# A change to a kernel

A Trainium2 kernel in raw Bass. Each change is traced through the code before it is run; then its result is given, and at the end why.

## The inputs

From the reference program:

~~~python
D_MODEL = 1024
BATCH = 1
SEQ = 1024
DEPTH = 1
DEC_BATCH = 8
DEC_SEQ = 4
PAST_LEN = 2048
PAGE_SIZE = 128
NORM_EPS = 1e-6
SSD_D_INNER = D_MODEL
SSD_HEAD_DIM = 64
SSD_N_HEADS = SSD_D_INNER // SSD_HEAD_DIM
SSD_N_GROUPS = 4
SSD_D_STATE = 128
SSD_CONV = 4
SSD_CHUNK = 128
SSD_CONV_DIM = SSD_D_INNER + 2 * SSD_N_GROUPS * SSD_D_STATE
ATT_WINDOWS = (128, 512, 2048)
ATT_DILATIONS = (1, 4, 16)
ATT_N_GROUPS = 3
ATT_HEADS = 8
ATT_HEAD_DIM = 64
ATT_WIDTH = ATT_HEADS * ATT_HEAD_DIM
ROPE_DIM = ATT_HEAD_DIM // 4
ROPE_THETA = 500000.0
MEM_LEN = 256
MEM_HEADS = 4
MEM_HEAD_DIM = 128
MEM_WIDTH = MEM_HEADS * MEM_HEAD_DIM
N_BRANCHES = 3
IN_SIZES = (SSD_D_INNER, SSD_CONV_DIM, SSD_N_HEADS, ATT_N_GROUPS * 3 * ATT_WIDTH, ATT_WIDTH, MEM_WIDTH, MEM_WIDTH, N_BRANCHES * D_MODEL)
D_IN_PROJ = sum(IN_SIZES)
NEG_INF = -1e30
kernel_name = 'hybrid_ssd_dilated_attn_decoder_step'
~~~

The reference program's inputs, by name, type and shape:

~~~text
x_prompt: float32 [1, 1024, 1024]
x_sample: float32 [8, 4, 1024]
mem_prompt: float32 [1, 256, 1024]
cache_win128_kv: float32 [8, 128, 2, 8, 64]
cache_win512_kv: float32 [8, 512, 2, 8, 64]
cache_win2048_kv: float32 [8, 2048, 2, 8, 64]
cache_mem_kv: float32 [8, 256, 2, 4, 128]
state_conv: float32 [8, 3, 2048]
state_ssm: float32 [8, 16, 64, 128]
norm_in_w: float32 [1024]
w_in: float32 [1024, 12304]
conv_w: float32 [4, 2048]
conv_b: float32 [2048]
dt_bias: float32 [16]
a_log: float32 [16]
d_skip: float32 [16]
ssd_norm_w: float32 [1024]
mem_norm_w: float32 [1024]
w_mem_kv: float32 [1024, 1024]
w_br_ssd: float32 [1024, 1024]
w_br_att: float32 [512, 1024]
w_br_mem: float32 [512, 1024]
w_out: float32 [1024, 1024]
norm_f_w: float32 [1024]
~~~

## The kernel

This version passes the check below. Parts that the changes do not touch are left out, as marked.

~~~python
from contextlib import ExitStack
import numpy as np
import concourse.bass as bass
from concourse import mybir
F32 = mybir.dt.float32
F32R = mybir.dt.float32r
ALU = mybir.AluOpType
ACT = mybir.ActivationFunctionType
AX = mybir.AxisListType.X
P = 128
D = 1024
KT8 = D // P
SEQ = 1024
NB = SEQ // P
BS, TS = 8, 4
NS = BS * TS
TOK = SEQ + NS
MEM = 256
HEADS, HD = 8, 64
AW = HEADS * HD
MH, MD = 4, 128
GROUPS = ((128, 1), (512, 4), (2048, 16))
NG = len(GROUPS)
# ... lines 24 to 33 left out
CW = 256
THIRD = TOK // 3
# ... lines 36 to 38 left out
NFT = 48
FT_XBC, FT_GATE, FT_QMEM, FT_ZMEM = 0, 16, 40, 44
def constants():
    i = np.arange(P)
    ident = (i[:, None] == i[None, :]).astype(np.float32)
# ... lines 44 to 66 left out
    new = []
# ... lines 68 to 80 left out
    at, offset = {}, 0
    for name, a in parts.items():
        at[name] = (offset, offset + a.shape[1])
        offset += a.shape[1]
    return np.ascontiguousarray(np.concatenate(list(parts.values()), 1), dtype=np.float32), at
CONST, CONST_AT = constants()
# ... lines 87 to 91 left out
PASSES = ((1, 4),)
# ... lines 93 to 95 left out
def plan():
# ... lines 97 to 121 left out
    units = []
# ... lines 123 to 184 left out
    for g in range(NG):
        for h in range(2):
            qkv = [chunk(k, (g, h), "w_in", C_QKV + g * 3 * AW + j * AW + CW * h) for j, k in enumerate("qkv")]
# ... lines 188 to 203 left out
    def gate_steps(k):
        steps = []
        for n in take(k):
            steps += [[s] for s in project(n) + [("split", n)]]
        return steps
    steps = gate_steps(N_SAMPLE_FILL)
    side = [[]] * 7
# ... lines 211 to 218 stand in the diff
        weight += 1
        if weight >= 4:
            side.append(group)
            group, weight = [], 0
    side += [group + [("skey", len(sets))], [("ssoft", 0)], [], [], [("ssoft", 1)], [], [], [("ssoft", 2)], [], []]
    sval = []
    for n in range(len(values)):
# ... lines 226 to 228 left out
    side += [sum(sval[i:i + 8], []) for i in range(0, len(sval), 8)]
    sched += spread(side, steps)
    steps = gate_steps(1)
    for i, x in enumerate([[("sod", 15)], [("soT", 5)], [("sout", 2)], [], [("ssd_setup",)], [("tail",)], [("ssd_dA",)]]):
        sched += x + steps[i]
    core = []
# ... lines 235 to 273 left out
    for s in [s for s in sched if s[0] == "split" and ("low", s[1]) not in sched]:
        i = sched.index(s)
        later = [k for k in range(i + 1, min(i + 16, len(sched))) if sched[k][0] == "pv" or sched[k][0] == "ssd" and sched[k][2] == 3]
        at = (later[0] if later else i) + 1
        sched.insert(at + (sched[at][0] == "turn" if at < len(sched) else 0), ("low", s[1]))
    return chunks, sched, units, sets, values, part_end
def build_program(nc, io, outs):
    chunks, sched, units, sets, values, part_end = plan()
# ... lines 282 to 333 left out
    o_use, o_count = {}, 0
# ... lines 335 to 355 left out
    with ExitStack() as ctx:
        def sem(name):
            return ctx.enter_context(nc.semaphore(name))
        def sb(stack, name, shape, dt=F32):
            return stack.enter_context(nc.sbuf_tensor(name, shape, dt))
        def dram(name, shape):
            return nc.dram_tensor(name, shape, F32, kind="Internal").ap()
        featT = dram("feat_T", [NFT, P, TOK])
        zrow = dram("z_rows", [TOK, D])
        zarow = dram("z_att_rows", [TOK, AW])
        qkv_s = dram("qkv_sample", [2, NS, NG * 3 * AW])
# ... lines 367 to 370 left out
        bank = [ctx.enter_context(nc.psum_tensor(f"bank{i}", [P, 512], F32)) for i in range(8)]
        con = sb(ctx, "con", [P, NCONST])
        def table(name):
            a, b = CONST_AT[name]
            return con[:, a:b]
# ... lines 376 to 423 left out
        area = ExitStack()
# ... lines 425 to 430 left out
        Vm = sb(area, "Vm", [P, 2, MH * MD])
        area.close()
        area = ExitStack()
        qmem = sb(area, "qmem", [P, MH, TOK])
        zmem = sb(area, "zmem", [P, MH, TOK])
        sb(area, "below_fraw_b", [P, 11 * D - 2 * MH * TOK])
        fraw_b = sb(area, "fraw_b", [P, 3 + SEQ + BS * (TS + 3)])
        area.close()
        area = ExitStack()
        QT = sb(area, "QT", [P, 4, SEQ])
        KTt = sb(area, "KT", [P, 4, SEQ])
        V = sb(area, "V", [P, NB, AW])
        area.close()
        area = ExitStack()
        mo = sb(area, "mo", [P, 2, NG, OROW])
        mz = sb(area, "mz", [P, 2, AW])
        macc = sb(area, "macc", [P, 2, AW])
        mtmp = sb(area, "mtmp", [P, AW])
        mst = sb(area, "mst", [P, 2, AW])
        mw = sb(area, "mw", [P, 128])
        area.close()
        NRING = 6
        area = ExitStack()
        sumrow = sb(area, "sumrow", [P, NG * 256 + 2 * NG * (P + NS)])
# ... lines 455 to 473 stand in the diff
        sb(area, "above_v_low", [P, NG * 256 + 2 * NG * (P + NS) + 2 * P - 3 * AW])
        v_high = sb(area, "v_high", [P, 4, AW], F32R)
        sb(area, "above_v_high", [P, 128 + 4 * AW + NS + 8 * NS + AW])
        vS_r = sb(area, "vS_r", [NG * NS, 3, AW], F32R)
        area.close()
        area = ExitStack()
# ... lines 480 to 492 left out
        area = ExitStack()
# ... lines 494 to 499 left out
        area = ExitStack()
# ... lines 501 to 514 left out
        sTn = obuf[0:NS, :, :].rearrange("p a c -> p (a c)")[:, 0:NG * 256].rearrange("p (g n) -> p g n", g=NG)
# ... lines 516 to 549 left out
        s_ptA = sem("s_ptA")
        s_ptD = sem("s_ptD")
        s_pv = sem("s_pv")
        s_o = sem("s_o")
# ... lines 554 to 583 left out
        def perm_out(i, dst):
            old, new = PASSES[i]
# ... lines 586 to 588 left out
        def perm_in(i, src):
            old, new = PASSES[i]
# ... lines 591 to 593 left out
        def third_parts(u, j):
            lo, hi = THIRD * j, THIRD * j + THIRD
# ... lines 596 to 609 left out
        def qz_stored(eng):
            for j in range(2):
                eng.wait_ge(s_fst[j], 16 * n_qz // 2)
# ... lines 613 to 696 left out
        s_mgd = sem("s_mgd")
        s_mge = sem("s_mge")
        s_mgl = [sem(f"s_mgl{i}") for i in range(2)]
        s_mgm = sem("s_mgm")
        s_mgs = [sem(f"s_mgs{i}") for i in range(2)]
        s_mgt = sem("s_mgt")
# ... lines 703 to 712 left out
        s_add = sem("s_add")
# ... lines 714 to 719 left out
        s_qsh = sem("s_qsh")
        s_qsl = sem("s_qsl")
# ... lines 722 to 731 left out
        s_snc = sem("s_snc")
        s_snp = sem("s_snp")
        s_so = sem("s_so")
        s_sost = sem("s_sost")
        s_sp = sem("s_sp")
        s_spz = sem("s_spz")
        s_sqc = sem("s_sqc")
        s_sqt = sem("s_sqt")
# ... lines 740 to 848 left out
        def merge_free(eng):
            eng.wait_ge(s_pv, len(units))
        def late_free(eng):
            eng.wait_ge(s_sost, 32 * (NG + 1))
# ... lines 853 to 859 left out
        def _(sp):
# ... lines 861 to 863 left out
            def load_gate(ft, br):
                sp.dma_start(gate1[:, br, :], featT[FT_GATE + 8 * (br + 1) + ft]).then_inc(s_g1[br], 16)
            for s in sched:
# ... lines 867 to 880 left out
                elif s[0] in ("load0", "split"):
# ... lines 882 to 886 left out
                    for i, src in enumerate(wsrc(n)):
                        sp.dma_start(w_raw[:, 4 * i:4 * i + 4, :], src).then_inc(s_w, 16)
                elif s[0] == "merge":
                    b = s[1]
                    if b == 0:
                        wait_row_stores(sp, s)
                        sp.wait_ge(s_pv, len(units))
                    if b >= 2:
                        sp.wait_ge(s_mgd, b - 1)
# ... lines 896 to 928 stand in the diff
                            sp.wait_ge(s_km, key_prod[old][0] + 1)
                        elif old < len(sets):
                            sp.wait_ge(s_skt, turn_no[old] + 1)
                        else:
                            sp.wait_ge(s_vl, old - len(sets) + 2)
                    if kind == "mem":
                        src = io["cache_mem_kv"][b, P * g:P * g + P, kv].rearrange("n h d -> n (h d)")
# ... lines 936 to 940 left out
                    sp.dma_start(kvring[:, q % NRING, :], src).then_inc(s_kv[q % NRING], 16)
# ... lines 942 to 971 left out
                elif s[0] == "p2" and s[3] == 0:
# ... lines 973 to 979 left out
                    sp.dma_start(gate2[:, :], featT[FT_GATE + ft]).then_inc(s_g2, 16)
                    sp.dma_start(acc2[:, :], accT[ft]).then_inc(s_g2, 16)
                elif s == ("ssd", 0, 0) or s[0] == "ssd" and s[2] == 3 and s[1] < NB:
# ... lines 983 to 987 left out
                    if c < NB:
                        sp.dma_start(xc[:, :, :], featT[0:16, :, P * c:P * c + P].rearrange("f p n -> p f n")).then_inc(s_xc, 16)
                    else:
                        sp.dma_start(xcs, featT[0:16, :, SEQ:].rearrange("f p n -> p f n")).then_inc(s_xc, 16)
# ... lines 992 to 1009 left out
                elif s[0] == "out":
# ... lines 1011 to 1017 left out
                    c0 = CW * chunks[n][1]
# ... lines 1019 to 1022 left out
        def _(pool):
# ... lines 1024 to 1031 left out
            for s in sched:
                if s[0] == "tok":
# ... lines 1034 to 1045 left out
                    else:
# ... lines 1047 to 1055 left out
                        if kind == "mk":
                            pool.dma_start(outs[5].rearrange("a t s h d -> (a t) s (h d)")[P * t:P * t + P, 0, CW * detail:CW * detail + CW], row).then_inc(st, 16)
# ... lines 1058 to 1062 left out
                        elif t == NB:
                            g, half = detail
                            j = "qkv".index(kind)
                            c0 = (g * 3 + j) * AW + CW * half
                            pool.dma_start(qkv_s.rearrange("a n c -> (a n) c")[:, c0:c0 + CW], row[0:2 * NS, :]).then_inc(st, 16)
# ... lines 1068 to 1071 left out
                elif s[0] == "feat" and s[3] == 2:
# ... lines 1073 to 1075 left out
                    if is_conv[(s[1], s[2])]:
                        c = conv_no[(s[1], s[2])]
                        fraw = fraw_of(c)
                        pool.dma_start(tailT[ft, :, 0:3], fraw[:, SEQ:SEQ + 3]).then_inc(s_tail[c % 2], 16)
                        pool.dma_start(tailT[ft, :, 3:35].rearrange("p (b t) -> p b t", t=TS),
                                       fraw[:, 3 + SEQ:].rearrange("p (b t) -> p b t", t=TS + 3)[:, :, 3:]).then_inc(s_tail[c % 2], 16)
                    elif ft >= FT_QMEM:
                        pool.dma_start(featT[ft, :, SEQ:], kept(ft)[:, SEQ:]).then_inc(s_fst[k % 2], 16)
                    else:
                        pool.dma_start(featT[ft], fstage[:, k % 2, :]).then_inc(s_fst[k % 2], 16)
                elif s[0] == "silu":
                    k = feat_no[(s[1], s[2])]
                    pool.wait_ge(s_silu, conv_no[(s[1], s[2])] + 1)
                    pool.dma_start(featT[chunks[s[1]][1] + s[2]], fstage[:, k % 2, :]).then_inc(s_fst[k % 2], 16)
                elif s[0] == "pv":
                    a = s[1]
                    u = units[a]
                    o = o_use[a]
                    if u[0] == "mem":
                        pool.wait_ge(s_o, o + 1)
                        pool.dma_start(yT[12:16, :, P * u[1]:P * u[1] + P].rearrange("h p n -> p h n"),
                                       obuf[:, o % 2, 0:512].rearrange("p (h n) -> p h n", h=MH)).then_inc(s_ost[o % 2], 16)
                    else:
                        pool.wait_ge(s_o, o + 1)
# ... lines 1100 to 1105 left out
                        else:
                            dsts = [(0, P, cols.rearrange("(i r) c -> r i c", r=8)[b])]
                        for p0, np_, dst in dsts:
                            pool.dma_start(dst, obuf[p0:p0 + np_, o % 2, 0:HROW]).then_inc(s_ost[o % 2], 16)
                elif s[0] == "mturn":
                    b = s[1]
                    pool.wait_ge(s_mge, b + 1)
# ... lines 1113 to 1123 stand in the diff
                    for i in range(2):
                        pool.dma_start(yT[8 + 4 * i:12 + 4 * i, :, SEQ:].rearrange("h p n -> p h n"), ysam[:, i, :, :]).then_inc(s_sost, 16)
                elif s[0] == "p1" and s[3] == 1 and s[4] == 2:
                    ft = chunks[s[1]][1] + s[2]
                    pool.wait_ge(s_p1, ft + 1)
                    pool.dma_start(accT[ft], acc_of(ft)[:, :]).then_inc(s_p1st[ft % 2], 16)
                elif s[0] == "ssd" and s[2] == 0:
# ... lines 1131 to 1138 left out
                    nc.gpsimd.tensor_tensor(skip[0:m, :].rearrange("p (h d) -> p h d", h=SH), xtok[0:m, :].rearrange("p (h d) -> p h d", h=SH),
                                            hrow[0:m, 2, :].unsqueeze(2).broadcast_to([m, SH, SP]), ALU.mult).then_inc(s_pool, 1)
# ... lines 1141 to 1164 left out
                elif s[0] == "tail":
                    pool.wait_ge(s_tle, 4)
                    pool.dma_start(outs[6][0], Lflat[0:3, :]).then_inc(s_tls, 16)
                    for b in range(BS):
                        pool.dma_start(outs[11][b], Lflat[4 + 4 * b:7 + 4 * b, :]).then_inc(s_tls, 16)
                elif s[0] == "out" and chunks[s[1]][1] == 3:
                    t = s[2]
                    pool.wait_ge(s_xn, n_norm + NB + 1 + t + 1)
                    if t < NB:
                        pool.dma_start(outs[0][0, P * t:P * t + P], orows[:, t, :]).then_inc(s_y, 16)
                    else:
                        pool.dma_start(outs[1].rearrange("b t d -> (b t) d"), orows[0:NS, t, :]).then_inc(s_y, 16)
# ... lines 1177 to 1184 left out
        def _(act):
            nchain = [0]
            def link(ins):
                nchain[0] += 1
                ins.then_inc(s_act, 1)
                act.wait_ge(s_act, nchain[0])
            def split_hi(n):
# ... lines 1192 to 1194 left out
                act.activation(w_hi[:, n % 2, :, :], w_raw[:, :, :], ACT.Copy).then_inc(s_whi, 1)
            def value_hi(n):
# ... lines 1197 to 1200 left out
                act.activation(v_hi(n), kvring[:, q % NRING, :], ACT.Copy).then_inc(s_vh, 1)
            for s in sched:
# ... lines 1203 to 1214 left out
                elif s[0] == "norm_h":
# ... lines 1216 to 1218 left out
                    for q in range(2):
                        src = bank[3 + 2 * (i % 2) + q][:, :].rearrange("p (k n) -> p k n", k=4)[:, :, 0:m]
                        act.activation(norm_dst(i, True, q), src, ACT.Copy).then_inc(s_hhi, 1)
# ... lines 1222 to 1225 left out
                elif s[0] == "dt_w":
                    act.wait_ge(s_par, 32)
                    act.activation(wdt[:, :, 0, :], wdt_raw[:, :, :], ACT.Copy).then_inc(s_dte, 1)
# ... lines 1229 to 1238 left out
                elif s[0] == "mem_out" or s[0] == "tok" and chunks[s[1]][0] not in ("mk", "mv"):
# ... lines 1240 to 1248 left out
                    elif kind == "v" and t < NB:
                        g, half = detail
                        dst = V[:, t, CW * half:CW * half + CW]
                        if t == 0:
                            if (g, half) == (0, 0):
                                act.wait_ge(s_o, n_mem)
# ... lines 1255 to 1267 left out
                elif s[0] == "feat":
# ... lines 1269 to 1287 left out
                    if conv:
                        fraw = fraw_of(conv_no[(n, f)])
                        if j < 2:
                            act.activation(fraw[:, 3 + THIRD * j:3 + THIRD * j + THIRD], psum, ACT.Copy).then_inc(s_pjev, 1)
                        else:
                            k0 = SEQ - 2 * THIRD
                            act.activation(fraw[:, 3 + 2 * THIRD:3 + SEQ], psum[:, 0:k0], ACT.Copy)
                            act.activation(fraw[:, 3 + SEQ:].rearrange("p (b t) -> p b t", t=TS + 3)[:, :, 3:],
                                           psum[:, k0:].rearrange("p (b t) -> p b t", t=TS), ACT.Copy).then_inc(s_pjev, 1)
# ... lines 1297 to 1302 left out
                elif s[0] == "perm":
# ... lines 1304 to 1309 left out
                    for j, (dst, src) in enumerate(perm_pairs(hTw, 0, 6, fwide[:, 0, :])):
# ... lines 1311 to 1313 left out
                        act.activation(dst[:, SEQ:], src[:, SEQ:], ACT.Copy).then_inc(s_prmh, 1)
# ... lines 1315 to 1333 left out
                elif s[0] == "ptrans":
# ... lines 1335 to 1339 left out
                    act.activation(softT[:, a % 2, 0:2, 0:kb, :],
                                   bank[5][:, 0:2 * kb * P].rearrange("p (h k n) -> p h k n", h=2, k=kb), ACT.Copy).then_inc(s_ptA, 1)
                elif s[0] == "merge":
                    b = s[1]
                    act.wait_ge(s_mgm, b + 1)
                    act.activation(mw[:, 32:56], mw[:, 0:24], ACT.Exp, scale=HD ** -0.5).then_inc(s_mgx, 1)
                elif s[0] == "mturn":
                    b = s[1]
                    act.wait_ge(s_mgt, b + 1)
                    if b >= 2:
# ... lines 1350 to 1365 stand in the diff
                    if v >= 2:
                        act.wait_ge(s_sks, v - 1)
                    act.activation(kset[:, v % 2, :, :], bank[5 + v % 2][:, :].rearrange("p (i n) -> p i n", i=4), ACT.Copy).then_inc(s_skA, 1)
                elif s == ("ssoft", 0):
                    act.wait_ge(s_sks, n_turns)
                    act.activation(sT[:, 0, :], bank[7][:, 256:512], ACT.Copy)
                    act.activation(mS, bank[7][:, 0:256], ACT.Copy).then_inc(s_sa, 1)
                    act.activation(vS_r[:, 1, :], vS[:, 0, :], ACT.Copy).then_inc(s_vh, 1)
# ... lines 1374 to 1382 left out
                elif s == ("ssoft", 2):
                    for half in range(2):
# ... lines 1385 to 1388 left out
                        hb = slice(4 * half, 4 * half + 4)
# ... lines 1390 to 1396 left out
                    act.activation(mP[:, :, :, 0:16], bank[7][:, 256:512].rearrange("p (k b r) -> p k b r", k=2, b=BS), ACT.Copy).then_inc(s_sc5, 1)
# ... lines 1398 to 1415 left out
                elif s[0] == "ya":
# ... lines 1417 to 1420 left out
                    act.activation(yAh[:, k, :], ya_slot(k), ACT.Copy).then_inc(s_yah, 1)
                elif s[0] == "yb":
                    k = s[1]
                    at = k % 3
                    act.wait_ge(s_kv[at], kv_loads(at) + 16 * len(range(at, KT8, 3)) + 16 * (k // 3 + 1))
                    if k == 6:
                        act.wait_ge(s_p1st[0], 16 * KT8 // 2)
                    act.activation(yBh[:, k, :], yb_slot(k), ACT.Copy).then_inc(s_yah, 1)
                elif s[0] == "ssd":
                    _, c, q = s
                    m = P if c < NB else NS
                    if q == 0:
# ... lines 1433 to 1439 left out
                        act.activation(xtok[0:m, 512:D], bank[4][0:m, :], ACT.Copy).then_inc(s_dxt, 1)
                        act.wait_ge(s_db, c + 1)
                        act.activation(btok[0:m, :], bank[5][0:m, :], ACT.Copy).then_inc(s_dbt, 1)
# ... lines 1443 to 1514 left out
        def _(dve):
            nchain = [0]
            def link(ins):
                nchain[0] += 1
                ins.then_inc(s_dve, 1)
                dve.wait_ge(s_dve, nchain[0])
# ... lines 1521 to 1530 left out
            def sum_heads(x):
                g, tok = where[x]
# ... lines 1533 to 1537 left out
            for s in sched:
# ... lines 1539 to 1577 left out
                elif s[0] == "tok" and chunks[s[1]][0] in ("q", "k"):
# ... lines 1579 to 1583 left out
                    at = 3 * NB if t == NB else g * NB + t
# ... lines 1585 to 1628 left out
                elif s[0] == "feat" and s[3] == 2 and is_conv[(s[1], s[2])]:
# ... lines 1630 to 1639 left out
                    for tap in range(CONV):
# ... lines 1641 to 1649 left out
                        else:
                            dve.scalar_tensor_tensor(y, x, wcol, y, ALU.mult, ALU.add)
                            dve.scalar_tensor_tensor(ys, xs, wcol, ys, ALU.mult, ALU.add).then_inc(s_conv, 1)
                elif s[0] == "scores":
# ... lines 1654 to 1660 left out
                    for j in range(2):
# ... lines 1662 to 1665 left out
                        else:
                            c0 = CONST_AT[mask][0]
                            ins = dve.tensor_tensor(dst, src, con[:, c0:c0 + w].unsqueeze(1).broadcast_to([P, 2, w]), ALU.add)
                        ins.then_inc(s_msk if j else s_msk3, 1)
                elif s[0] == "softmax":
# ... lines 1671 to 1688 left out
                    if u[0] == "mem":
                        dve.wait_ge(s_exp, a + 1)
                        link(dve.reciprocal(mstat[:, slot, 8:12], mstat[:, slot, 0:4]))
                        dve.tensor_tensor(soft[:, slot, :, :], soft[:, slot, :, :],
                                          mstat[:, slot, 8:12].unsqueeze(2).broadcast_to([P, 4, CW]), ALU.mult).then_inc(s_pn, 1)
                elif s[0] == "ptrans":
# ... lines 1695 to 1699 left out
                    dve.tensor_copy(softT[:, a % 2, 2:4, 0:kb, :],
                                    bank[6][:, 0:2 * kb * P].rearrange("p (h k n) -> p h k n", h=2, k=kb)).then_inc(s_ptD, 1)
                elif s[0] == "pv":
# ... lines 1703 to 1705 left out
                    if u[0] == "mem":
# ... lines 1707 to 1710 left out
                        dve.tensor_tensor(obuf[:, o % 2, 0:512].rearrange("p (h n) -> p h n", h=MH),
                                          bank[7][:, :].rearrange("p (h n) -> p h n", h=MH),
                                          zmem[:, :, P * t:P * t + P], ALU.mult).then_inc(s_o, 1)
                    else:
                        dve.wait_ge(s_pv, a + 1)
                        dve.wait_ge(s_exp, a + 1)
                        dve.tensor_copy(obuf[:, o % 2, 0:CW], bank[7][:, 0:CW]).then_inc(s_o, 1)
                elif s[0] == "merge":
# ... lines 1719 to 1727 left out
                    e = mw[:, 32:56].rearrange("p (g h) -> p g h", g=NG)
                    le = mw[:, 64:88].rearrange("p (g h) -> p g h", g=NG)
# ... lines 1730 to 1732 left out
                    dve.tensor_tensor(gfh(mw[:, 0:24]), top, fh(mm).unsqueeze(1).broadcast_to([P, NG, 2, HH]), ALU.subtract).then_inc(s_mgm, 1)
                    dve.wait_ge(s_mgx, b + 1)
                    link(dve.tensor_tensor(gfh(mw[:, 64:88]), tot, gfh(mw[:, 32:56]), ALU.mult))
                    link(dve.tensor_tensor(r, le[:, 0, :], le[:, 1, :], ALU.add))
                    link(dve.tensor_tensor(r, r, le[:, 2, :], ALU.add))
                    link(dve.reciprocal(r, r))
                    link(dve.tensor_tensor(le, e, r.unsqueeze(1).broadcast_to([P, NG, HEADS]), ALU.mult))
                    if b >= 2:
                        dve.wait_ge(s_mgt, b - 1)
                    acc = macc[:, sl, :].rearrange("p (f h d) -> p f h d", f=2, h=HH)
                    tmp = mtmp[:, :].rearrange("p (f h d) -> p f h d", f=2, h=HH)
                    for g in range(NG):
                        o = halves[:, g, :, 0:CW].rearrange("p f (h d) -> p f h d", h=HH)
                        w = fh(le[:, g, :]).unsqueeze(3).broadcast_to([P, 2, HH, HD])
                        if g == 0:
                            link(dve.tensor_tensor(acc, o, w, ALU.mult))
                        else:
                            link(dve.tensor_tensor(tmp, o, w, ALU.mult))
# ... lines 1751 to 1775 stand in the diff
                    dve.wait_ge(s_kv[n % NRING], 16 * (n // NRING + 1))
                    dve.wait_ge(s_qb, x + 1)
                    if x >= 2:
                        dve.wait_ge(s_kr, x - 1)
                    dve.tensor_tensor(prod[:, x % 2, :], kvring[:, n % NRING, :], bank[3 + x % 4][:, :], ALU.mult).then_inc(s_km, 1)
                    if x >= 1:
                        sum_heads(x - 1)
                    if x == n_prods - 1:
                        sum_heads(x)
                        dve.tensor_copy(pm_late[:, :], zero_col.broadcast_to([P, 4 * AW]))
# ... lines 1786 to 1791 left out
                elif s == ("ssoft", 0):
                    a, b_ = CONST_AT["old"]
                    n0 = CONST_AT["new"][0]
                    dve.wait_ge(s_sks, n_turns)
                    dve.wait_ge(s_kr, n_prods)
                    dve.tensor_copy(turned_r[:, :], zero_col.broadcast_to([P, 4 * AW])).then_inc(s_kr, 1)
                    for half in range(2):
# ... lines 1799 to 1803 left out
                        new = bank[3 + half][:, 384:480].rearrange("p (g n) -> p g n", g=NG)
# ... lines 1805 to 1825 left out
                elif s == ("ssoft", 2):
                    dve.wait_ge(s_vh, 1)
                    dve.tensor_tensor(vS_r[:, 2, :], vS[:, 0, :], vS_r[:, 1, :].bitcast(F32), ALU.subtract).then_inc(s_vl, 1)
# ... lines 1829 to 1841 left out
                    dve.tensor_tensor(mP[:, :, :, 16:32], bank[7][:, 256:512].rearrange("p (k b r) -> p k b r", k=2, b=BS),
                                      mP[:, :, :, 0:16].bitcast(F32), ALU.subtract).then_inc(s_sc6, 1)
# ... lines 1844 to 1847 left out
                elif s[0] == "sod":
                    x = s[1]
                    y = turned_with(x)
                    nh, name, n, at = (HEADS, "head_att", 64, x % 2) if x < BS else (MH, "head_mem", 32, x % 4)
# ... lines 1852 to 1857 left out
                    dve.tensor_tensor(odiag[y % 2][n * at:n * at + n, :].rearrange("p (h d) -> p h d", h=nh),
                                      part_bank(x)[0:n, :].rearrange("p (h d) -> p h d", h=nh),
                                      table(name)[0:n, :].unsqueeze(2).broadcast_to([n, nh, AW // nh]), ALU.mult).then_inc(s_od, 1)
                elif s == ("sout", 2):
                    dve.wait_ge(s_oT, 6)
                    dve.wait_ge(s_spz, 16 * 9)
# ... lines 1864 to 1872 left out
                elif s[0] == "ssd_setup":
# ... lines 1874 to 1882 left out
                    dve.tensor_scalar(sc[:, 7, :], sc[:, 9, :], 1.0, None, ALU.add).then_inc(s_s0, 1)
# ... lines 1884 to 2053 left out
                elif s[0] == "out":
# ... lines 2055 to 2059 left out
                    c0 = CW * chunks[n][1]
# ... lines 2061 to 2070 left out
        def _(pe):
            ident = table("ident")
# ... lines 2073 to 2112 left out
            for s in sched:
# ... lines 2114 to 2144 left out
                elif s[0] in ("tok", "feat"):
# ... lines 2146 to 2157 left out
                    hi, lo = (lambda k: place_hi(u, k)), (lambda k: place_lo(u, k))
# ... lines 2159 to 2188 left out
                elif s[0] == "turn":
# ... lines 2190 to 2193 left out
                    if kind == "mk":
                        pe.wait_ge(s_pjev, proj[("tok", n, 1)] + 1)
                    else:
                        pe.wait_ge(s_rope, roped[("tok", n, t)] + 1)
# ... lines 2198 to 2201 left out
                    for i in range(4 if kind == "mk" else 2):
                        at = (c + i // 2) % 4
                        ins = pe.transpose(bank[7 if kind == "mk" else 3][:, P * i:P * i + P], rows[:, at, P * (i % 2):P * (i % 2) + P], ident)
                    ins.then_inc(s_turn, 1)
                elif s[0] == "scores":
# ... lines 2207 to 2211 left out
                    if u[0] == "mem":
                        t = u[1]
                        if a == 0:
                            pe.wait_ge(s_pjev, max(v for x, v in proj.items() if x[0] == "feat" and chunks[x[1]][1] >= FT_QMEM) + 1)
# ... lines 2216 to 2229 left out
                elif s[0] == "ptrans":
# ... lines 2231 to 2236 left out
                    if a >= 1:
                        pe.wait_ge(s_ptA, a)
                        pe.wait_ge(s_ptD, a)
                    for h in range(4):
                        for k in range(kb):
                            c0 = ((h % 2) * kb + k) * P
                            ins = pe.transpose(bank[5 + h // 2][:, c0:c0 + P], soft[:, a % 2, h, P * k:P * k + P], ident)
                    ins.then_inc(s_pt, 1)
                elif s[0] == "pv":
# ... lines 2246 to 2249 left out
                    pe.wait_ge(s_ptA, a + 1)
                    pe.wait_ge(s_ptD, a + 1)
                    if o >= 1:
                        pe.wait_ge(s_o, o)
# ... lines 2254 to 2260 left out
                    else:
# ... lines 2262 to 2264 left out
                        for h in range(4):
                            c0 = (4 * half + h) * HD
                            for k in range(kb):
                                ins = pe.matmul(bank[7][:, HD * h:HD * h + HD], softT[:, a % 2, h, k, :],
                                                V[:, b0 + k, c0:c0 + HD], start=(k == 0), stop=(k == kb - 1))
                    ins.then_inc(s_pv, 1)
                elif s[0] == "mturn":
                    b = s[1]
                    if b == 0:
                        pe.wait_ge(s_msk, len(units))
                    if b >= 2:
                        pe.wait_ge(s_mge, b - 1)
                    pe.wait_ge(s_mgd, b + 1)
                    for i in range(4):
# ... lines 2279 to 2313 stand in the diff
                    v = turn_no.get(n, n_turns)
                    if n < len(sets):
# ... lines 2316 to 2322 stand in the diff
                        for i in range(4):
                            ins = pe.transpose(bank[5 + v % 2][:, P * i:P * i + P], kvring[:, n % NRING, P * i:P * i + P], ident)
                        ins.then_inc(s_skt, 1)
                    if v >= 1:
                        w = v - 1
                        kind, b, g, t = sets[turn_set[w]]
                        keys_evicted(pe, w)
                        for i in range(4):
                            if kind == "att":
                                out = bank[7][:, 256:512].rearrange("p (n h) -> p n h", h=HEADS)[:, TS * b:TS * b + TS, 2 * i:2 * i + 2]
                                ins = pe.matmul(out, kset[:, w % 2, i, :], qbd[:, 0, i, TS * b:TS * b + TS, :], start=True, stop=True)
                            else:
                                out = bank[7][:, P * g:P * g + P].rearrange("p (b t h) -> p b t h", t=TS, h=MH)[:, b, :, i]
                                ins = pe.matmul(out, kset[:, w % 2, i, :], mq[:, i, TS * b:TS * b + TS], start=True, stop=True)
                        ins.then_inc(s_sks, 1)
                elif s == ("ssoft", 0):
                    pe.wait_ge(s_sa, 1)
                    pe.wait_ge(s_kr, n_prods)
                    for half in range(2):
                        for g in range(NG):
                            pe.transpose(bank[3 + half][:, P * g:P * g + P], sT[:, g, P * half:P * half + P], ident)
                            ins = pe.transpose(bank[3 + half][:, 384 + NS * g:384 + NS * g + NS], sTn[:, g, P * half:P * half + P], ident[0:NS, 0:NS])
# ... lines 2345 to 2348 left out
                elif s == ("ssoft", 2):
                    for half in range(2):
# ... lines 2351 to 2353 left out
                        pe.transpose(bank[3 + half][0:NG * NS, 0:P], srow[:, half, NG * P:], ident).then_inc(s_sb, 1)
# ... lines 2355 to 2383 left out
                elif s[0] == "soT":
                    x = s[1]
                    pe.wait_ge(s_od, last_part(x) + 1)
                    tok = table("tok_att" if x < BS // 2 else "tok_mem")
                    w = NS // 4 if x < BS // 2 else NS // 2
                    c0 = 32 * x if x < BS // 2 else 128 + 64 * (x - BS // 2)
# ... lines 2390 to 2408 left out
                elif s[0] in ("p1", "p2", "out"):
# ... lines 2410 to 2426 left out
                    if s[0] == "out":
                        t = s[2]
                        m = P if t < NB else NS
                        c0 = P * t
# ... lines 2431 to 2554 left out
OUTS = [(1, SEQ, D), (BS, TS, D), (1, 128, 2, HEADS, HD), (1, 512, 2, HEADS, HD), (1, SEQ, 2, HEADS, HD),
        (1, MEM, 2, MH, MD), (1, CONV - 1, CD), (1, SH, SP, SN), (BS, TS, 2, HEADS, HD), (BS, TS, 2, HEADS, HD),
        (BS, TS, 2, HEADS, HD), (BS, CONV - 1, CD), (BS, SH, SP, SN)]
def kernel(**inputs):
# ... lines 2559 to 2565 left out
    outs = [nc.dram_tensor(f"out_{i}", shape, F32, kind="ExternalOutput").ap() for i, shape in enumerate(OUTS)]
# ... lines 2567 to 2569 left out
~~~

## The check

Each version is built for the chip and then run in the instruction-level simulator with its race detector on. The run must end, and the outputs must be finite and agree with the reference within bounds. A version can fail by a data race, a semaphore race, a deadlock, NaN or inf, wrong values, a read of memory that it has not written, or a refusal by the build. The simulator fills memory that was never written with NaN and refuses most reads of bytes that still belong to an earlier tile.

## Change 1, to the kernel above

~~~diff
--- before.py
+++ after.py
@@ -211,8 +211,7 @@
     for b in range(NB):
         side += [[("merge", b)], [], [("mturn", b - 1)] if b else [], []]
     side += [[("mturn", NB - 1)]]
-    for g in range(NG):
-        side += [[("sprep", g)], []]
+    side += [[("sprep", 0)], [], [("sscore", 0)], []]
     group, weight = [], 0
     for n, x in enumerate(sets):
         group.append(("skey", n))
@@ -455,19 +454,20 @@
         sb(area, "pad_s", [P, 2 * P])
         qbd = sb(area, "qbd", [P, NG, 4, NS, 2])
         kTs = sb(area, "kTs", [P, NG, 4, NS])
-        qS = sb(area, "q_s", [2 * NS, NG - 1, AW], F32R)
+        qS = sb(area, "q_s", [P, AW], F32R)
+        sb(area, "pad_q", [P, AW - NS])
         pm_late = sb(area, "pm_late", [P, 4 * AW], F32R)
-        unit_r = sb(area, "unit_r", [2 * NS, NS], F32R)
+        unit_r = sb(area, "unit_r", [P, 2 * NS], F32R)
         ysam = sb(area, "ysam", [P, 2, 4, NS])
         zas = sb(area, "zas", [NS, AW])
         vS = sb(area, "vS", [NG * NS, 3, AW])
-        qkS = sb(area, "qkS", [NS, 2, AW])
+        qkS = sb(area, "qkS", [NG * NS, 2, AW])
         kvring = sb(area, "kvring", [P, NRING, AW])
         mq = sb(area, "mq", [P, MH, NS])
         mzs = sb(area, "mzs", [P, MH, NS])
         sT = sumrow[:, 0:NG * 256].rearrange("p (g n) -> p g n", g=NG)
         srow = sumrow[:, NG * 256:].rearrange("p (h n) -> p h n", h=2)
-        slow = sumrow[0:NS, 0:2 * AW].rearrange("p (j c) -> p j c", j=2)
+        slow = kvring[0:NG * NS, 4:6, :]
         area.close()
         area = ExitStack()
         v_low = sb(area, "v_low", [P, 3, AW], F32R)
@@ -896,33 +896,30 @@
                     for g in range(NG):
                         sp.dma_start(mo[:, b % 2, g, :], orow[g][P * b:P * b + P]).then_inc(s_mgl[b % 2], 16)
                     sp.dma_start(mz[:, b % 2, :], zarow[P * b:P * b + P]).then_inc(s_mgl[b % 2], 16)
+                    if b == 1:
+                        for g in range(NG):
+                            src = qkv_s[:, :, 3 * AW * g:3 * AW * g + 3 * AW].rearrange("a n (j c) -> a n j c", j=3)
+                            own = slice(NS * g, NS * g + NS)
+                            sp.dma_start(qkS[own, :, :], src[0, :, 0:2, :]).then_inc(s_sp, 16)
+                            sp.dma_start(slow[own, :, :], src[1, :, 0:2, :]).then_inc(s_sp, 16)
+                            for part in range(2):
+                                sp.dma_start(vS[own, 2 * part, :], src[part, :, 2, :]).then_inc(s_sp, 16)
                 elif s[0] == "sprep":
-                    g = s[1]
-                    src = qkv_s[:, :, 3 * AW * g:3 * AW * g + 3 * AW].rearrange("a n (j c) -> a n j c", j=3)
-                    if g:
-                        sp.wait_ge(s_sqt, g)
-                        if g == 2:
-                            sp.wait_ge(s_qsl, 1)
-                        sp.wait_ge(s_sost, 32 * g)
-                    sp.dma_start(qkS[:, :, :], src[0, :, 0:2, :]).then_inc(s_sp, 16)
-                    for part in range(2):
-                        sp.dma_start(vS[NS * g:NS * g + NS, 2 * part, :], src[part, :, 2, :]).then_inc(s_sp, 16)
-                    if g == 0:
-                        sp.wait_ge(s_mgt, NB)
-                        sp.wait_ge(s_mgd, NB)
-                        for i in range(2):
-                            sp.wait_ge(s_mgs[i], 16 * 4)
-                    sp.dma_start(slow, src[1, :, 0:2, :]).then_inc(s_sp, 16)
-                    if g == 0:
-                        qz_stored(sp)
-                        for h in range(MH):
-                            sp.dma_start(mq[:, h, :], featT[FT_QMEM + h, :, SEQ:]).then_inc(s_spz, 16)
-                            sp.dma_start(mzs[:, h, :], featT[FT_ZMEM + h, :, SEQ:]).then_inc(s_spz, 16)
-                        sp.dma_start(zas[0:NS, :], zarow[SEQ:]).then_inc(s_spz, 16)
+                    sp.wait_ge(s_mgd, NB)
+                    qz_stored(sp)
+                    for h in range(MH):
+                        sp.dma_start(mq[:, h, :], featT[FT_QMEM + h, :, SEQ:]).then_inc(s_spz, 16)
+                        sp.dma_start(mzs[:, h, :], featT[FT_ZMEM + h, :, SEQ:]).then_inc(s_spz, 16)
+                    sp.wait_ge(s_mge, NB)
+                    for i in range(2):
+                        sp.wait_ge(s_mgs[i], 16 * 4)
+                    sp.dma_start(zas[0:NS, :], zarow[SEQ:]).then_inc(s_spz, 16)
                 elif s[0] in ("skey", "sval") and s[1] < len(sets):
                     q = s[1] + (len(sets) if s[0] == "sval" else 0)
                     kv = int(s[0] == "sval")
                     kind, b, g, t = (values if kv else sets)[s[1]]
+                    if q in (4, 5):
+                        sp.wait_ge(s_add, 1)
                     if q >= NRING:
                         old = q - NRING
                         if old in key_prod:
@@ -1113,11 +1110,11 @@
                     pool.dma_start(yT[8:12, :, P * b:P * b + P].rearrange("i p n -> p i n"),
                                    mst[:, b % 2, :].rearrange("p (i n) -> p i n", i=4)).then_inc(s_mgs[b % 2], 16)
                 elif s[0] == "sprep":
-                    g = s[1]
-                    pool.wait_ge(s_add, g + 1)
-                    out = outs[8 + g].rearrange("b t s h d -> (b t) s (h d)")
-                    pool.dma_start(out[:, 0, :], qkS[:, 1, :]).then_inc(s_sost, 16)
-                    pool.dma_start(out[:, 1, :], vS[NS * g:NS * g + NS, 0, :]).then_inc(s_sost, 16)
+                    pool.wait_ge(s_add, 2)
+                    for g in range(NG):
+                        out = outs[8 + g].rearrange("b t s h d -> (b t) s (h d)")
+                        pool.dma_start(out[:, 0, :], qkS[NS * g:NS * g + NS, 1, :]).then_inc(s_sost, 16)
+                        pool.dma_start(out[:, 1, :], vS[NS * g:NS * g + NS, 0, :]).then_inc(s_sost, 16)
                 elif s == ("sout", 2):
                     wait_part1_stores(pool)
                     pool.wait_ge(s_so, 1)
@@ -1350,16 +1347,19 @@
                         act.wait_ge(s_mgs[b % 2], 16 * (b // 2))
                     act.activation(mst[:, b % 2, :], bank[3 + b % 2][:, :], ACT.Copy).then_inc(s_mge, 1)
                 elif s[0] == "sprep":
-                    g = s[1]
-                    act.wait_ge(s_add, g + 1)
-                    if g == 0:
-                        for j in range(2):
-                            r = slice(NS * j, NS * j + NS)
-                            act.activation(unit_r[r, :], table("ident")[r, r], ACT.Copy)
-                    else:
-                        act.activation(qS[0:NS, g - 1, :], qkS[:, 0, :], ACT.Copy).then_inc(s_qsh, 1)
-                    act.wait_ge(s_snp, g + 1)
-                    act.activation(sTn[:, g, :], bank[7][0:NS, 0:256], ACT.Copy).then_inc(s_snc, 1)
+                    act.wait_ge(s_add, 1)
+                    for g in (1, 2):
+                        hi = slice(NS * g, NS * g + NS)
+                        act.activation(qS[hi, :], qkS[hi, 0, :], ACT.Copy).then_inc(s_qsh, 1)
+                elif s[0] == "sscore":
+                    for i in range(2):
+                        act.wait_ge(s_mgs[i], 16 * 4)
+                    for k, c0 in enumerate((0, NS, NS, 2 * NS)):
+                        r = slice(NS * k, NS * k + NS)
+                        act.activation(unit_r[r, :], table("ident")[r, c0:c0 + 2 * NS], ACT.Copy)
+                    act.wait_ge(s_snp, 1)
+                    act.activation(sTn[:, 0:2, :], bank[7][0:NS, :].rearrange("p (g n) -> p g n", g=2), ACT.Copy)
+                    act.activation(sTn[:, 2, :], bank[3][0:NS, 0:256], ACT.Copy).then_inc(s_snc, 1)
                 elif s[0] == "skey" and s[1] in turn_no and on_act[turn_no[s[1]]]:
                     v = turn_no[s[1]]
                     act.wait_ge(s_skt, v + 1)
@@ -1751,25 +1751,21 @@
                             link(dve.tensor_tensor(acc, acc, tmp, ALU.add))
                     dve.tensor_tensor(macc[:, sl, :], macc[:, sl, :], mz[:, sl, :], ALU.mult).then_inc(s_mgd, 1)
                 elif s[0] == "sprep":
-                    g = s[1]
-                    if g == 0:
-                        dve.wait_ge(s_mgt, NB)
-                        for i in range(2):
-                            dve.wait_ge(s_mgs[i], 16 * 4)
-                        dve.wait_ge(s_mgd, NB)
-                        link(dve.memset(qbd[:, :, :, :, :], 0.0))
-                    dve.wait_ge(s_sp, 64 * (g + 1))
-                    dve.tensor_tensor(qkS[:, :, :], qkS[:, :, :], slow[:, 0:2, :], ALU.add)
-                    new = vS[NS * g:NS * g + NS, :, :]
-                    dve.tensor_tensor(new[:, 0, :], new[:, 0, :], new[:, 2, :], ALU.add).then_inc(s_add, 1)
-                    dve.wait_ge(s_sqt, g + 1)
-                    q = bank[5][:, 0:128].rearrange("p (i n) -> p i n", i=4)
-                    if g:
-                        dve.wait_ge(s_qsh, g)
-                        dve.tensor_tensor(qS[NS:2 * NS, g - 1, :], qkS[:, 0, :], qS[0:NS, g - 1, :].bitcast(F32), ALU.subtract).then_inc(s_qsl, 1)
-                    dve.tensor_copy(qbd[0:64, g, :, :, 0], q[0:64])
-                    dve.tensor_copy(qbd[64:128, g, :, :, 1], q[64:128])
-                    dve.tensor_copy(kTs[:, g, :, :], bank[5][:, 128:256].rearrange("p (i n) -> p i n", i=4)).then_inc(s_sqc, 1)
+                    dve.wait_ge(s_mgd, NB)
+                    dve.wait_ge(s_sp, 16 * 12)
+                    dve.tensor_tensor(qkS[:, :, :], qkS[:, :, :], slow, ALU.add).then_inc(s_add, 1)
+                    dve.tensor_tensor(vS[:, 0, :], vS[:, 0, :], vS[:, 2, :], ALU.add).then_inc(s_add, 1)
+                    link(dve.memset(qbd[:, :, :, :, :], 0.0))
+                    dve.wait_ge(s_sqt, 1)
+                    q = bank[5][:, 0:384].rearrange("p (i g n) -> p g i n", i=4, g=NG)
+                    dve.tensor_copy(qbd[0:64, :, :, :, 0], q[0:64])
+                    dve.tensor_copy(qbd[64:128, :, :, :, 1], q[64:128])
+                    dve.tensor_copy(kTs[:, :, :, :], bank[6][:, 0:384].rearrange("p (i g n) -> p g i n", i=4, g=NG)).then_inc(s_sqc, 1)
+                    dve.wait_ge(s_qsh, 2)
+                    for g, at in ((1, 0), (2, 3)):
+                        hi = slice(NS * g, NS * g + NS)
+                        ins = dve.tensor_tensor(qS[NS * at:NS * at + NS, :], qkS[hi, 0, :], qS[hi, :].bitcast(F32), ALU.subtract)
+                    ins.then_inc(s_qsl, 1)
                 elif s[0] == "skey" and s[1] in key_prod:
                     n = s[1]
                     x = key_prod[n][0]
@@ -2279,35 +2275,32 @@
                         ins = pe.transpose(bank[3 + b % 2][:, P * i:P * i + P], macc[:, b % 2, P * i:P * i + P], ident)
                     ins.then_inc(s_mgt, 1)
                 elif s[0] == "sprep":
-                    g = s[1]
-                    pe.wait_ge(s_add, g + 1)
-                    if g == 0:
-                        pe.wait_ge(s_ptA, len(units))
-                        pe.wait_ge(s_ptD, len(units))
-                        pe.wait_ge(s_o, o_count)
-                        pe.wait_ge(s_mge, NB)
-                    else:
-                        pe.wait_ge(s_sqc, g)
+                    pe.wait_ge(s_add, 1)
+                    pe.wait_ge(s_ptA, len(units))
+                    pe.wait_ge(s_ptD, len(units))
                     for j in range(2):
                         for i in range(4):
-                            c0 = P * j + NS * i
-                            ins = pe.transpose(bank[5][:, c0:c0 + NS], qkS[:, j, P * i:P * i + P], ident[0:NS, 0:NS])
+                            ins = pe.transpose(bank[5 + j][:, 96 * i:96 * i + 96], qkS[:, j, P * i:P * i + P], ident[0:96, 0:96])
                     ins.then_inc(s_sqt, 1)
-                    pe.wait_ge(s_sqc, g + 1)
-                    if g:
-                        pe.wait_ge(s_snc, g)
-                    for i in range(4):
-                        ins = pe.matmul(bank[7][0:NS, 0:256].rearrange("p (n h) -> p n h", h=8)[:, :, 2 * i:2 * i + 2],
-                                        kTs[:, g, i, :], qbd[:, g, i, :, :], start=True, stop=True)
+                elif s[0] == "sscore":
+                    pe.wait_ge(s_sqc, 1)
+                    pe.wait_ge(s_o, o_count)
+                    pe.wait_ge(s_mge, NB)
+                    for g in range(NG):
+                        out = bank[7][0:NS, 256 * g:256 * g + 256] if g < 2 else bank[3][0:NS, 0:256]
+                        for i in range(4):
+                            ins = pe.matmul(out.rearrange("p (n h) -> p n h", h=8)[:, :, 2 * i:2 * i + 2],
+                                            kTs[:, g, i, :], qbd[:, g, i, :, :], start=True, stop=True)
                     ins.then_inc(s_snp, 1)
                 elif s[0] == "skey" and s[1] in key_prod:
                     x, g, tok = key_prod[s[1]]
-                    pe.wait_ge(s_qsl, g)
+                    pe.wait_ge(s_qsl, 1)
+                    pe.wait_ge(s_snc, 1)
                     if x >= 4:
                         pe.wait_ge(s_km, x - 3)
                     elif x >= 2:
-                        pe.wait_ge(s_sqc, NG)
-                    pe.matmul(bank[3 + x % 4][:, :], unit_r[:, tok:tok + 1].broadcast_to([2 * NS, P]), qS[:, g - 1, :],
+                        pe.wait_ge(s_sqc, 1)
+                    pe.matmul(bank[3 + x % 4][:, :], unit_r[:, NS * (g - 1) + tok:NS * (g - 1) + tok + 1].broadcast_to([P, P]), qS[:, :],
                               start=True, stop=True).then_inc(s_qb, 1)
                 elif s[0] == "skey":
                     n = s[1]
@@ -2316,7 +2309,7 @@
                         pe.wait_ge(s_kv[n % NRING], 16 * (n // NRING + 1))
                         if v == 0:
                             pe.wait_ge(s_km, n_prods)
-                            pe.wait_ge(s_snc, NG)
+                            pe.wait_ge(s_snc, 1)
                             pe.wait_ge(s_spz, 16 * 9)
                         if v >= 2:
                             keys_evicted(pe, v - 2)
~~~

### Trace

**1. The diff, hunk by hunk.**
- Plan: three `sprep` events become one `("sprep", 0)` plus one `("sscore", 0)`, two slots apart.
- Allocation: `qS` becomes [128,512], then a 480-element `pad_q`; `unit_r` is [128,64], `qkS` [96,2,512]; `slow` becomes `kvring[0:96, 4:6]`.
- SP: twelve loads of q, k, v move to merge 1; `sprep` keeps the nine `s_spz` loads; ring loads 4 and 5 wait on `s_add`.
- Pool: six output stores after `s_add` 2.
- ACT: `qS` high halves, then `unit_r` and `sTn` in `sscore`.
- DVE: whole-width adds, one `qbd`/`kTs` fill, `qS` low halves.
- PE: transposes to banks 5 and 6, scores to banks 7 and 3, product waits; `s_snc` target NG becomes 1.

**2. Addresses, in floats per partition from the area base.** `sumrow` 0–1728, `pad_s` to 1984, `qbd` to 2752, `kTs` to 3136, `qS` to 3648, `pad_q` to 4128, `pm_late` to 6176, `unit_r` to 6240. The old sum was 3136+1024+2048+32 = 6240, so everything later keeps its place: `ysam` to 6496, `zas` to 7008, `vS` to 8544, `qkS` to 9568, `kvring` to 12640. The `v_low` area puts `v_high` at 1984–4032 and `vS_r` at 4032+2976 = 7008, still on `vS`. `pm_late` at 4128 clears `v_high`. Widening `qkS` in partitions costs no free bytes.

**3. Early loads at merge 1: do they hit live data?** `vS`, `qkS` and ring slots 4–5 (11616–12640) lie over `KT` and `V`. SP waited `s_pv >= len(units)` at merge 0, so PE's reads are finished. The merge area is 6*OROW + 3712 floats; OROW is left out. It stays below 7008 for OROW up to 549; two half rows of 256 values plus eight statistics would give 528, hence 6880. The end of `fraw_b` (12288–12347) lies beyond `V` under slot 5; what orders its tail store is in left-out lines. The source `qkv_s` was ordered by waits before the old `sprep`, whose body had none for it; `wait_row_stores(sp, s)` at merge 0 precedes the new loads, though its body is left out.

**4. Load count.** Per group there are one `qkS`, one `slow` and two `vS` loads: 4*3 = 12 DMAs, 192. DVE waits `16 * 12`, the full total, so no partial mixture of completions can satisfy it. Group rows 0–31, 32–63 and 64–95 are all written before the 96-partition adds read them.

**5. Slot 4/5 reuse.** Could a key load overwrite `slow` before DVE reads it? For q = 4 and 5, SP executes `sp.wait_ge(s_add, 1)`, and the first increment sits on the add that reads `slow`. Slots 0–3 hold no borrowed data. The borrowed loads increment `s_sp`, leaving the `s_kv` counts intact.

**6. Removed DVE waits.** Formerly DVE waited on `s_mgt` and `s_mgs` before touching the area. `qbd` and `kTs` (1984–3136) cover only `mo`, which DVE itself finished at `s_mgd` = 8. `qS` reaches into `mz`; ACT writes it after `s_add`, hence also after `s_mgd` 8. DVE later zeros `pm_late`, over `macc` and part of `mst`. It first waits for the last `s_qb`; that matmul follows all `mturn` transposes on PE, and waits `s_snc`, which ACT raises after both `s_mgs` reached 64. The chain reaches both old users.

**7. `unit_r` and `zas` over `mst`.** ACT waits `s_mgs[i]` at 64 (four merges each) before writing `unit_r`. SP waits `s_mgd` 8, `s_mge` 8 and both `s_mgs` before loading `zas`, which also covers `mw`. `mq` and `mzs` lie past 12640 and need none of the merge waits.

**8. Transposes.** Input [96,128] with `ident[0:96, 0:96]` yields [128,96], four per bank, 384 of 512 columns. Bank 5 is freed by `s_ptA` and bank 6 by `s_ptD`, both at `len(units)`. Column 96*i + 32*g + n holds token n of group g, matching `"p (i g n) -> p g i n"`. Each `qbd` copy has free dims 3, 4, 32 on either side, within a four-level pattern. The memset is linked before the copies.

**9. Scores.** PE waits `s_sqc` 1, `s_o` for bank 7 and `s_mge` 8 for bank 3. Groups 0 and 1 fill 0–255 and 256–511 of bank 7; group 2 takes bank 3. Every matmul is a complete one-step group on its own columns, so clearing the bank's bits destroys no pending sum; the Trainium skill's PSUM page says the clear affects bits, not data. ACT evicts both before `s_snc`. `sTn` reuses `obuf`; its stores precede the merge loads of `orow`, a chain carried through `s_mgl` and `s_add`, with the store waits themselves left out.

**10. The selection matrix.** For k = 0..3 the identity starts at columns 0, 32, 32, 64. Rows 0–31 and 32–63 select columns 0–31; rows 64–95 and 96–127 select 32–63. Low group 1 is in `qS` rows 0–31, high group 1 in 32–63, high group 2 in 64–95, low group 2 in 96–127. Thus `NS * (g - 1) + tok` picks precisely high plus low for token `tok`. Zeros multiply finite values because every row is written. Each DVE subtraction has both inputs starting in the same quadrant, 32 or 64, as the vector page asks.

**11. Product ordering.** `s_qsl` rises once, on the second subtraction of a FIFO engine, after `s_qsh` 2. PE also waits `s_snc`, covering `unit_r` and bank 3. x = 1 uses bank 4, freed by `s_mge`; x = 2 and 3 use banks 5 and 6, freed by `s_sqc` 1; from x = 4 `s_km` governs. The first turn waits `s_snc` 1, which is now the final value, before bank 7 is reused.

**12. Cycle check.** DVE raises `s_add`; PE and ACT answer with `s_sqt` and `s_qsh`; DVE then raises `s_sqc` and `s_qsl`; PE `sscore` raises `s_snp`; ACT raises `s_snc`. No link points backwards. In `sprep` SP waits only for merges, turns and stores already earlier in each engine's order, and ring loads 4 and 5 wait for `s_add`, raised in DVE's earlier `sprep`. Pool's six stores make `s_sost` 96 and the two later ones 128 = 32*(NG+1), as `late_free` needs. `s_spz` gets 4+4+1 = 9 loads.

**13. Weighing.** No printed line gives a fault. The riskiest new access is the early fill of ring slots 4 and 5: before it `s_pv` guards PE's reads of `V`, after it `s_add` guards the reload. Residual risk lies in left-out users of changed counters, the `fraw_b` tail and any alias of the shifted `pm_late`. The forecast is that the check passes.

Verdict before the run: it passes the check (chance of passing: 79 in 100).

### Result

The version passed the check. It also gave the right result on a Trainium2 chip.

## Why change 1 passed

A near version failed with a data race:

~~~text
RaceCondition: Single-core race (core 0)
WRITE(unit_r) without proper synchronization with prior op READ(mst) that updates s_mgs0 to 64, but this WRITE only waited on s_mgs0 >= 48. The prior op is SDMA packets on SWDGE queue 0 (qPoolDynamic) engines 0,1,2,3,4,5,6,7,8,9,10,11,12,13,14,15 (#251 on engine 0).
Prior Instruction I-1408 :  PL DMACopy wait:S[s_mge]>=7 out=[dt.float32@y_T_set+1082112:[[1056, 128], [135168, 4], [1, 128]]] in=[dt.float32@mst_set:[[1024, 128], [128, 4], [1, 128]]] queue=qPoolDynamic mode=Copy oob_is_err=True cce_op=AluOpType.bypass single_packet=False ant_dge_precooked=False  update:S[s_mgs0]+=16
[cut]
~~~

From that version to this one:

~~~diff
--- before.py
+++ after.py
@@ -1349,11 +1349,13 @@
                 elif s[0] == "sprep":
                     act.wait_ge(s_add, 1)
-                    for k, c0 in enumerate((0, NS, NS, 2 * NS)):
-                        r = slice(NS * k, NS * k + NS)
-                        act.activation(unit_r[r, :], table("ident")[r, c0:c0 + 2 * NS], ACT.Copy)
                     for g in (1, 2):
                         hi = slice(NS * g, NS * g + NS)
                         act.activation(qS[hi, :], qkS[hi, 0, :], ACT.Copy).then_inc(s_qsh, 1)
                 elif s[0] == "sscore":
+                    for i in range(2):
+                        act.wait_ge(s_mgs[i], 16 * 4)
+                    for k, c0 in enumerate((0, NS, NS, 2 * NS)):
+                        r = slice(NS * k, NS * k + NS)
+                        act.activation(unit_r[r, :], table("ident")[r, c0:c0 + 2 * NS], ACT.Copy)
                     act.wait_ge(s_snp, 1)
                     act.activation(sTn[:, 0:2, :], bank[7][0:NS, :].rearrange("p (g n) -> p g n", g=2), ACT.Copy)
~~~

The tightest place is ACT's write of `unit_r`, whose bytes lie over `mst`. Pool's stores read `mst` for the last merges.

In the kernel before the change, DVE's `sprep` waited `s_mgs[i], 16 * 4` before raising `s_add`, and ACT wrote `unit_r` only after `s_add`. The change drops those DVE waits, so `s_add` no longer says that the stores have finished reading.

Here ACT itself runs `act.wait_ge(s_mgs[i], 16 * 4)` for both slots in `sscore`, directly before the `unit_r` copies. Four stores of 16 per slot make 64, so all eight are done.

The near version wrote `unit_r` in `sprep` after only `act.wait_ge(s_add, 1)`. ACT's last wait on slot 0 was in `mturn` 6, `16 * (b // 2)` = 48. The message names that pair: `WRITE(unit_r)` against the `READ(mst)` taking `s_mgs0` to 64, with only 48 awaited. I-1408 waits `s_mge` 7, hence b = 6.

The message points to the rule: a write over bytes that a DMA reads must be ordered after that read, which here is shown by `s_mgs0` at 64. The Trainium skill's DMA page likewise says only the full increment shows completion. The moved copies still precede their reader, since PE waits `s_snc` before the product matmuls.

The trace in hindsight. Step 7 decided it: ACT waits 64 on both `s_mgs` before `unit_r`, the exact order whose absence raced in the near version. Step 6 rightly carries it on to `pm_late`. Step 13 ranked the early fill of ring slots 4 and 5 as riskiest, while the near version's race was at `unit_r`.

Recounted: the layout to 12640, 12 loads (192), 96 and 128 on `s_sost`, and 384 columns per bank hold.

Step 3 guessed OROW as 528. Steps 3 and 9 leaned on left-out store waits, and step 3 also on the order of the `fraw_b` tail store. The pass settles those doubts for the simulator; the correct chip result is separate support there, not proof of every order.

To carry over. When a change removes an engine's wait on store completions, list every engine that relied on it through a later semaphore, and check that each write over the stored buffer still waits for the full count, including the last stores that an in-loop wait lagging two trips leaves uncovered.
